# A change to a kernel

A Trainium2 kernel in Tile for eight cores. Each change is traced through the code before it is run; then its result is given, and at the end why.

## The inputs

From the reference program:

~~~python
D_MODEL = 1024
BATCH = 1
SEQ = 2048
DEPTH = 1
D_MIX = D_MODEL
D_CONV = D_MIX // 2
CONV_KERNEL = 31
D_GLA_V = D_MIX - D_CONV
D_GLA_K = D_GLA_V // 2
GLA_HEADS = 4
HEAD_K = D_GLA_K // GLA_HEADS
HEAD_V = D_GLA_V // GLA_HEADS
GATE_RANK = 16
GATE_TAU = 16.0
CHUNK = 64
D_FF = ((8 * D_MODEL + 3 * 256 - 1) // (3 * 256)) * 256
D_IN = 2 * D_CONV + 2 * D_GLA_K + 2 * D_GLA_V + GATE_RANK
EPS = 1e-6
kernel_name = "hybrid_conv_gla_adaln_block"
_drawn_inputs = setup_float32
def setup_float32(seed: int = 0) -> dict:
    key = jax.random.key(0)
    ks = jax.random.split(key, 20)
    f32 = jnp.float32
    def nrm(k, shape, scale):
        return jax.random.normal(k, shape, f32) * scale
    return {
        "x": nrm(ks[0], (BATCH, SEQ, D_MODEL), 1.0),
        "c": nrm(ks[1], (BATCH, D_MODEL), 1.0),
        "w_ada": nrm(ks[2], (DEPTH, D_MODEL, 6 * D_MODEL), D_MODEL ** -0.5),
        "b_ada": nrm(ks[3], (DEPTH, 6 * D_MODEL), 0.02),
        "g_mix": 1.0 + nrm(ks[4], (DEPTH, D_MODEL), 0.02),
        "w_in": nrm(ks[5], (DEPTH, D_MODEL, D_IN), D_MODEL ** -0.5),
        "conv_w": nrm(ks[6], (DEPTH, CONV_KERNEL, D_CONV), CONV_KERNEL ** -0.5),
        "conv_b": nrm(ks[7], (DEPTH, D_CONV), 0.02),
        "ln_g": 1.0 + nrm(ks[8], (DEPTH, D_CONV), 0.02),
        "ln_b": nrm(ks[9], (DEPTH, D_CONV), 0.02),
        "w_a2": nrm(ks[10], (DEPTH, GATE_RANK, D_GLA_K), GATE_RANK ** -0.5),
        "b_a2": nrm(ks[11], (DEPTH, D_GLA_K), 0.02),
        "gla_norm_g": 1.0 + nrm(ks[12], (DEPTH, HEAD_V), 0.02),
        "w_out": nrm(ks[13], (DEPTH, D_MIX, D_MODEL), D_MIX ** -0.5),
        "g_ffn": 1.0 + nrm(ks[14], (DEPTH, D_MODEL), 0.02),
        "w_ffn_in": nrm(ks[15], (DEPTH, D_MODEL, 2 * D_FF), D_MODEL ** -0.5),
        "w_ffn_out": nrm(ks[16], (DEPTH, D_FF, D_MODEL), D_FF ** -0.5),
        "w_ada_final": nrm(ks[17], (D_MODEL, 2 * D_MODEL), D_MODEL ** -0.5),
        "b_ada_final": nrm(ks[18], (2 * D_MODEL,), 0.02),
        "g_final": 1.0 + nrm(ks[19], (D_MODEL,), 0.02),
    }
def setup_float32(seed=0):
    import zlib
    import numpy as np
    out = dict(_drawn_inputs(seed))
    spreads = {}
    factors = {'g_mix': 4.868,
     'conv_b': 48.919,
     'ln_g': 64.0,
     'ln_b': 64.0,
     'b_a2': 8.0,
     'gla_norm_g': 8.0,
     'g_ffn': 15.584,
     'g_final': 9.499,
     'b_ada_final': 3.147}
    for name, (base, spread) in spreads.items():
        noise = np.random.default_rng([zlib.crc32(name.encode()), seed]).standard_normal(out[name].shape)
        drawn = base * np.exp(spread * noise) if base else spread * noise
        out[name] = __import__('jax').numpy.asarray(drawn.astype(out[name].dtype))
    for name, factor in factors.items():
        out[name] = (out[name] * factor).astype(out[name].dtype)
    return out
def setup_inputs():
    return {k: jnp.asarray(v).astype(jnp.bfloat16) for k, v in setup_float32(0).items()}
~~~

## The kernel

This version passes the check below. Parts that the changes do not touch are left out, as marked.

~~~python
import math
import ml_dtypes
import numpy as np
from concourse import bass, mybir
from concourse.libnrt import PhysicalAddress
from concourse.replica_groups import get_dma_mask_from_physical, logical_to_physical_core_id
F32 = mybir.dt.float32
BF = mybir.dt.bfloat16
I32 = mybir.dt.int32
ACT = mybir.ActivationFunctionType
ALU = mybir.AluOpType
ENG = mybir.EngineType
NR = 8
TOK = 256
D = 1024
KC = 8
HALO = 32
W = TOK + HALO
UW = W + 2
ZW = TOK + 28
DFF = 2816
NF = DFF // 128
EPS = 1e-6
O_CV, O_CG, O_Q, O_K, O_V, O_OG, O_A = 0, 512, 1024, 1280, 1536, 2048, 2560
CLAMP = 40.0 * 16.0
CORES = ("core_a", "core_b", "hbm")
SPLIT = 4
def input_shard_spec():
    return {
        "c": (None, CORES),
        "w_ada": (None, CORES, None),
        "w_ada_final": (CORES, None),
    }
def kernel(tc, ins, outs):
    nc = tc.nc
    G = [list(range(NR))]
# ... lines 37 to 40 left out
    cb_np[:, 256:288] = np.tile(np.eye(32), (4, 1))
# ... lines 42 to 53 left out
    V, S, P, PE, SP = nc.vector, nc.scalar, nc.gpsimd, nc.tensor, nc.sync
    def after(ins, dep):
        tc.add_manual_dep(ins.ins, dep.ins.name, mybir.DependencyInfo(mybir.DependencyClass.Sync, mybir.DependencyReason.DATA), reason="pace")
    def T(pool, shape, dt, name, **kw):
        return pool.tile(list(shape), dt, name=name, tag=kw.pop("tag", name), **kw)
# ... lines 59 to 63 left out
    ):
        def PS(shape, dt, tag, name):
            bufs = {"mm": 4, "tp": 2, "oo": 2}[tag]
            return ps.tile(list(shape), dt, name=name, tag=tag, bufs=bufs)
        def rsq(o, v, add, n):
            P.tensor_scalar(v, v, add, None, ALU.add)
            P.tensor_tensor(o, v, mhalf[:, 0:n], ALU.pow)
        bulk = []
        def load(o, i, deep=3, dep=None):
            d = SP.dma_start(out=o, in_=i)
            if dep is not None:
                after(d, dep)
            if len(bulk) >= deep:
                after(d, bulk[-deep])
            bulk.append(d)
        base_cm = tc.sbuf_pool(name="base", bufs=1)
# ... lines 80 to 82 left out
        V.memset(wina[:], 0.0)
        wada = [T(base, [128, 2048], BF, "wada%d" % i, tag="wada", bufs=3) for i in range(3)]
        cwz = T(base, [128, 16, 8], BF, "cwz")
        dgz = T(base, [128, 16, 8, 32], BF, "dgz")
        hT = T(base, [128, KC, W], BF, "hT")
        wa2 = T(base, [16, 256], BF, "wa2")
        gnb = T(base, [128, 128], BF, "gnb")
        evB = [T(cst, [36, 512], BF, "evB%d" % i) for i in range(3)]
        front_cm = tc.sbuf_pool(name="front", bufs=1)
        front = front_cm.__enter__()
        cstb = T(cst, [128, 804], BF, "cstb")
        ident, maskb, id32, sel4, selr = cstb[:, 0:128], cstb[:, 128:256], cstb[:, 256:288], cstb[0:36, 288:292], cstb[0:36, 292:804]
        ccol = T(cst, [128, 1], BF, "ccol")
        SP.dma_start(out=ccol[:], in_=ins["c"][0, :].unsqueeze(1))
        wadah = [wada[0][:].rearrange("p (j h c) -> p h j c", j=4, h=2)[:, h, :, :] for h in range(2)]
        wadav = [ins["w_ada"][0, :, 0:2048].rearrange("p (j h c) -> p h j c", j=4, h=2)[:, h, :, :] for h in range(2)]
        S.dma_start(out=wadah[0], in_=wadav[0])
        S.dma_start(out=ident, in_=cb_d[:, 0:128])
        pid = nc.sync.partition_id()
        xt = T(cst, [128, 2, D], BF, "xt")
        xh = T(front, [HALO, D], BF, "xh")
        xr = ins["x"][0, bass.ds(pid * TOK, TOK), :].rearrange("(b p) d -> p b d", p=128)
        SP.dma_start(out=xt[:, 0, :], in_=xr[:, 0, :])
        SP.dma_start(out=wadah[1], in_=wadav[1])
        SP.dma_start(out=xt[:, 1, :], in_=xr[:, 1, :])
# ... lines 108 to 117 left out
        S.activation(warm0[:], deps[:], ACT.Sqrt)
        SP.dma_start(out=prm[2:18, :], in_=ins["b_ada"][0, 0:2048].rearrange("(a b) -> a b", b=128))
        SP.dma_start(out=prm[18:26, :], in_=ins["g_mix"][0, :].rearrange("(a b) -> a b", b=128))
        SP.dma_start(out=prm[0:2, :], in_=ins["b_a2"][0, :].rearrange("(a b) -> a b", b=128))
        SP.dma_start(out=cstb[:, 128:804], in_=cb_d[:, 128:804])
        SP.dma_start(out=xh[:], in_=ins["x"][0, bass.ds((pid * TOK + (2048 - HALO)) % 2048, HALO), :])
        wv = ins["w_in"][0, :, :].rearrange("(k p) n -> p k n", p=128)
        def load_in(c0, c1, k0=0, k1=KC, dep=None):
            load(win[:, k0:k1, c0:c1], wv[:, k0:k1, c0:c1], dep=dep)
        load(wina[:, :, 0:16], wv[:, :, O_A: O_A + 16])
        rk = T(cst, [128, 16], F32, "rk")
        onesf = T(cst, [128, 256], F32, "onesf")
# ... lines 130 to 136 left out
        def mod_partial(w, name, dt, pool):
            p = PS([128, 512], F32, "mm", "pm_" + name)
            for j in range(4):
                PE.matmul(p[32 * j: 32 * j + 32, :], lhsT=cact[:], rhs=w[:, 512 * j: 512 * j + 512], start=True, stop=True, tile_position=(0, 32 * j))
            sb = T(pool, [128, 512], dt, "sm_" + name)
            return p, sb
        junk = T(front, [128, D], BF, "junk")
        junk2 = T(front, [128, D], BF, "junk2")
        rs = T(cst, [128, 3], F32, "rs")
        ssb = T(front, [128, 2], F32, "ssb")
        def x_half(b):
            V.tensor_tensor_reduce(junk2[:, 0:512], xt[:, b, 0:512], xt[:, b, 0:512], 1.0, D * EPS, ALU.mult, ALU.add, ss[:, 2 * b: 2 * b + 1])
            S.activation(junk[:, 0:512], xt[:, b, 512:1024], ACT.Square, accum_out=ssb[:, b:b + 1])
            S.activation(rs[:, 2 * b: 2 * b + 1], ssb[:, b:b + 1], ACT.Sqrt, bias=ss[:, 2 * b: 2 * b + 1])
# ... lines 151 to 153 left out
        def mod_a(h):
            for j in range(4):
                PE.matmul(pmA[32 * j: 32 * j + 32, 256 * h: 256 * h + 256], lhsT=cact[:], rhs=wadah[h][:, j, :], start=True, stop=True, tile_position=(0, 32 * j))
        def warm_up(n, w=512):
            p = PS([128, w], F32, "mm", "pwarm")
            for _ in range(n):
                PE.matmul(p[:], lhsT=onesm[:], rhs=wada[0][:, 0:w], start=True, stop=True)
        xn = T(front, [128, 2, D], BF, "xn")
        def x_norm(b):
            V.reciprocal(rs[:, 2 * b: 2 * b + 1], rs[:, 2 * b: 2 * b + 1])
            V.tensor_scalar(xn[:, b, :], xt[:, b, :], rs[:, 2 * b: 2 * b + 1], None, ALU.mult)
        mod_a(0)
        S.copy(smA[:, 0:256], pmA[:, 0:256])
# ... lines 167 to 169 left out
        smA_done = S.copy(smA[:, 256:512], pmA[:, 256:512])
        load_in(O_K, O_K + 256, dep=smA_done)
        SP.dma_start(out=wa2[:], in_=ins["w_a2"][0, :, :])
        load_in(O_V, O_V + 512, 0, 4)
        load_in(O_V, O_V + 512, 4, 8)
        with tc.collective(replica_groups=G, shared_outs=[evA[:]], sems=1) as cc:
            inc = cc.remote_dma_broadcast_einops(evA[:], smA[0:128:32, :], remote_sem=cc.sems[0], repeat="R p f -> S (R p) f")
            x_norm(0)
            x_half(1)
            S.activation(junk[0:HALO, :], xh[:], ACT.Square, accum_out=ss[0:HALO, 1:2])
            S.activation(rs[0:HALO, 1:2], ss[0:HALO, 1:2], ACT.Sqrt, bias=deps[0:HALO, :])
            cc.wait_inc(cc.sems[0], inc, acquire=[evA[:]])
        xnh = T(base, [HALO, D], BF, "xnh")
        prmT = T(cst, [128, 26], F32, "prmT")
        prm2T = T(cst, [128, 20], F32, "prm2T")
        cbT, lgT, lbT = (prm2T[:, a:a + 4] for a in (8, 12, 16))
        ba2T = prmT[:, 0:2]
        g32 = T(cst, [128, 16], F32, "g32")
        nb2 = T(cst, [128, 2], F32, "nb2")
        xT = [PS([128, 3, TOK], BF, "oo", "xT0"), PS([128, 3, TOK], BF, "oo", "xT1"), PS([128, 2, TOK], BF, "tp", "xT2")]
        def x_transpose(b):
            for k in range(KC):
                PE.transpose(xT[k // 3][:, k % 3, 128 * b: 128 * b + 128], xn[:, b, 128 * k: 128 * k + 128], ident)
        warm_up(2)
        x_transpose(0)
        pr0 = PS([128, 64], BF, "mm", "pr0")
        PE.transpose(pr0[:, 0:26], prm[:], ident[0:26, 0:26])
        x_norm(1)
        V.tensor_copy(prmT[:], pr0[:, 0:26])
        V.tensor_scalar(g32[:, 0:8], prmT[:, 18:26], 32.0, None, ALU.mult)
        mA = PS([128, 4, 4], F32, "mm", "mA")
        for cc_ in range(4):
            PE.matmul(mA[:, cc_, :], lhsT=evA[:, 128 * cc_: 128 * cc_ + 128], rhs=sel4[0:32, :], start=True, stop=True)
        mAs = T(cst, [128, 4, 4], F32, "mAs")
        V.tensor_tensor(mAs[:], mA[:].rearrange("p c j -> p j c"), prmT[:, 2:18].rearrange("p (j c) -> p j c", c=4), ALU.add)
        sh1 = mAs[:, 0:2, :].rearrange("p j c -> p (j c)")
        A1 = T(cst, [128, 8], F32, "A1")
        V.scalar_tensor_tensor(A1[:], mAs[:, 2:4, :].rearrange("p j c -> p (j c)"), 1.0, g32[:, 0:8], ALU.add, ALU.mult)
        warm_up(1)
        x_transpose(1)
        V.tensor_scalar(nb2[:], ba2T, -1.0, None, ALU.mult)
        KORD = (0, 3, 1, 4, 2, 5, 6, 7)
        for k in KORD:
            src = xT[k // 3][:, k % 3, :]
            if k // 3 != 1:
                V.tensor_scalar(hT[:, k, HALO:], src, A1[:, k:k + 1], sh1[:, k:k + 1], ALU.mult, ALU.add)
            else:
                S.activation(hT[:, k, HALO:], src, ACT.Identity, bias=sh1[:, k:k + 1], scale=A1[:, k:k + 1])
        V.reciprocal(rs[0:HALO, 1:2], rs[0:HALO, 1:2])
        V.tensor_scalar(xnh[:], xh[:], rs[0:HALO, 1:2], None, ALU.mult)
        def halo():
            xhT = PS([128, KC, HALO], BF, "tp", "xhT")
            for k in range(KC):
                PE.transpose(xhT[:, k, :], xnh[:, 128 * k: 128 * k + 128], ident[0:HALO, 0:HALO])
            return xhT
        def halo_evac(xhT):
            xhs = T(mid, [128, 2 * KC, HALO], F32, "xhs", tag="f2", bufs=2)[:, 0:KC, :]
            V.tensor_tensor(xhs, xhT[:], A1[:].unsqueeze(2).to_broadcast([128, KC, HALO]), ALU.mult)
            V.tensor_tensor(hT[:, :, 0:HALO], xhs, sh1.unsqueeze(2).to_broadcast([128, KC, HALO]), ALU.add)
        front_cm.__exit__(None, None, None)
        mid_cm = tc.sbuf_pool(name="mid", bufs=1)
        mid = mid_cm.__enter__()
        load_in(O_Q, O_Q + 256)
        prm2 = T(mid, [20, 128], BF, "prm2")
        cwr = T(mid, [128, 128], BF, "cwr2")
        P.memset(cwr[:], 0.0)
        SP.dma_start(out=cwr[0:124, :], in_=ins["conv_w"][0, :, :].rearrange("k (b c) -> (k b) c", c=128))
        SP.dma_start(out=prm2[0:8, :], in_=ins["g_ffn"][0, :].rearrange("(a b) -> a b", b=128))
        SP.dma_start(out=prm2[8:12, :], in_=ins["conv_b"][0, :].rearrange("(a b) -> a b", b=128))
        SP.dma_start(out=prm2[12:16, :], in_=ins["ln_g"][0, :].rearrange("(a b) -> a b", b=128))
        SP.dma_start(out=prm2[16:20, :], in_=ins["ln_b"][0, :].rearrange("(a b) -> a b", b=128))
        load(wada[1][:], ins["w_ada"][0, :, 2048:4096])
        load(wada[2][:], ins["w_ada"][0, :, 4096:6144])
        wada.append(T(base, [128, 2048], BF, "wada3", tag="wada", bufs=3))
        load(wada[3][:], ins["w_ada_final"][:, :])
        SP.dma_start(out=rk[:], in_=rank_d[bass.ds(pid, 1), :, :].rearrange("o p f -> p (o f)"))
        for h in range(2):
            load_in(O_CG + 256 * h, O_CG + 256 * h + 256)
            load_in(O_CV + 256 * h, O_CV + 256 * h + 256)
        for i in range(3):
            src = ins["b_ada_final"][:] if i == 2 else ins["b_ada"][0, 2048 * (i + 1): 2048 * (i + 2)]
            SP.dma_start(out=evB[i][32:36, :], in_=src.rearrange("(a b) -> a b", b=512))
        SP.dma_start(out=gnb[:], in_=ins["gla_norm_g"][0, :].partition_broadcast(128))
        load_in(O_OG, O_OG + 512, 0, 4)
        load_in(O_OG, O_OG + 512, 4, 8)
        gl = T(cst, [96, 512], BF, "gl")
        P.memset(gl[:], 0.0)
        wout = T(wgt, [128, KC, D], BF, "wout")
        wov = ins["w_out"][0, :, :].rearrange("(k p) n -> p k n", p=128)
        wfi = ins["w_ffn_in"][0, :, :].rearrange("(k p) n -> p k n", p=128)
        wg, wu = [], []
        def load_ffn(g, pool=wgt, tag="", bufs=3):
            a = T(pool, [128, KC, 256], BF, "wg%d" % g, tag="wg" + tag, bufs=bufs)
            b = T(pool, [128, KC, 256], BF, "wu%d" % g, tag="wu" + tag, bufs=bufs)
            load(a[:], wfi[:, :, g * 256: g * 256 + 256])
            load(b[:], wfi[:, :, DFF + g * 256: DFF + g * 256 + 256])
            wg.append(a)
            wu.append(b)
        def proj_T(col, m, n0, name):
            p = PS([128, W - n0], F32, "mm", name)
            for k in range(KC):
                PE.matmul(p[0:m, :], lhsT=win[:, k, col: col + m], rhs=hT[:, k, n0:], start=k == 0, stop=k == KC - 1)
            return p
        evG = T(mid, [128, NR, 260], BF, "evG")
        ccm = tc.collective(replica_groups=G, shared_outs=[evG[:]] + [e[0:32, :] for e in evB], sems=2)
        cc = ccm.__enter__()
        pa = PS([128, TOK], F32, "mm", "pa")
        pks = [PS([128, TOK], F32, "mm", "pk%d" % hp) for hp in range(2)]
        LAG = 2
        for i in range(KC + LAG):
            for p, m, col, j in ((pa, wina, 0, i), (pks[0], win, O_K, i - LAG), (pks[1], win, O_K + 128, i - LAG)):
                if 0 <= j < KC:
                    PE.matmul(p[:], lhsT=m[:, KORD[j], col: col + 128], rhs=hT[:, KORD[j], HALO:], start=j == 0, stop=j == KC - 1)
        aT = T(mid, [16, TOK], BF, "aT")
        S.copy(aT[:], pa[0:16, :])
        qs = T(mid, [128, 4, 128], BF, "qs")
        ks = T(mid, [128, 4, 128], BF, "ks")
        for hp in range(2):
            p = pks[hp]
            V.tensor_copy(ks[:, 2 * hp: 2 * hp + 2, :], p[:].rearrange("p (b t) -> p b t", b=2))
        zp = PS([128, 2, TOK], F32, "mm", "zp")
        for hp in range(2):
            PE.matmul(zp[:, hp, :], lhsT=wa2[:, 128 * hp: 128 * hp + 128], rhs=aT[:], start=True, stop=True)
        sp_ = T(mid, [128, 2, TOK], F32, "sp_")
        C = T(mid, [128, 4, 128], F32, "C")
        for hp in range(2):
            S.activation(sp_[:, hp, :], zp[:, hp, :], ACT.Softplus, bias=nb2[:, hp:hp + 1], scale=-1.0)
            V.tensor_tensor_scan(C[:, 2 * hp: 2 * hp + 2, :].rearrange("p a t -> p (a t)"), onesf[:], sp_[:, hp, :], 0.0, ALU.mult, ALU.add)
        warm = T(mid, [128, 1], F32, "warm")
        S.activation(warm[:], nb2[:, 0:1], ACT.Exp, scale=0.0)
        C4 = C[:].rearrange("p a (i t) -> p (a i) t", t=32)
        Cend = C[:].rearrange("p (h b) t -> p h b t", b=2)[:, :, :, 127]
        dU = T(mid, [128, 4, 128], F32, "dU", tag="f2", bufs=2)
        V.tensor_tensor(dU[:], C[:], C[:, :, 127:128].to_broadcast([128, 4, 128]), ALU.subtract)
        vv = T(mid, [128, 2, 512], BF, "vv")
        def proj_v(b):
            p = PS([128, 512], F32, "mm", "pv")
            for k in range(KC):
                PE.matmul(p[:], lhsT=hT[:, k, HALO + 128 * b: HALO + 128 * b + 128], rhs=win[:, k, O_V: O_V + 512], start=k == 0, stop=k == KC - 1)
            S.copy(vv[:, b, :], p[:])
        def proj_q(hp):
            p = proj_T(O_Q + 128 * hp, 128, HALO, "pq")
            S.activation(qs[:, 2 * hp: 2 * hp + 2, :], p[:].rearrange("p (b t) -> p b t", b=2), ACT.Copy, scale=0.125)
# ... lines 313 to 326 left out
        P.memset(Bs[:, 0:4:2, 0:1], 0.0)
        P.tensor_copy(Bs[:, :, 1:4], C[:, :, 31:127:32])
        P.tensor_copy(Bs[:, 1:4:2, 0:1], C[:, 0:4:2, 127:128])
        dI = T(mid, [128, 16, 32], F32, "dI")
        P.tensor_tensor(dI[:], C4, Bs[:].rearrange("p a (i o) -> p (a i) o", o=1).to_broadcast([128, 16, 32]), ALU.subtract)
        dB = T(mid, [128, 4, 128], F32, "dB")
        P.tensor_tensor(dB[:], C[:], Bs[:, :, 0:1].to_broadcast([128, 4, 128]), ALU.subtract)
        dm = T(mid, [128, 16, 32], F32, "dm", tag="f2", bufs=2)
        V.tensor_tensor(dm[:], C4, C4[:, :, 15:16].to_broadcast([128, 16, 32]), ALU.subtract)
        V.tensor_scalar(dm[:], dm[:], CLAMP, -CLAMP, ALU.min, ALU.max)
        xhT = halo()
        halo_evac(xhT)
        proj_v(1)
        em = T(mid, [128, 4, 128], BF, "em", tag="e1", bufs=2)
        ep = T(mid, [128, 4, 128], BF, "ep", tag="e1", bufs=2)
        dmf = dm[:].rearrange("p (a i) t -> p a (i t)", a=4)
        S.activation(em[:], dmf, ACT.Exp, scale=-1.0 / 16.0)
        S.activation(ep[:], dmf, ACT.Exp, scale=1.0 / 16.0)
        proj_q(0)
        pr2 = PS([128, 256], BF, "tp", "pr2")
        PE.transpose(pr2[:, 0:20], prm2[:], ident[0:20, 0:20])
        PE.transpose(pr2[:, 128:256], cwr[:], ident)
        V.tensor_copy(prm2T[:], pr2[:, 0:20])
        V.tensor_scalar(g32[:, 8:16], prm2T[:, 0:8], 32.0, None, ALU.mult)
        cwT = T(mid, [128, 128], BF, "cwT")
        V.tensor_scalar(cwT[:], pr2[:, 128:256], 0.5, None, ALU.mult)
        cw4 = cwT[:].rearrange("p (j s b) -> p s b j", s=4, b=4)
        cz4 = cwz[:].rearrange("p (b q) j -> p q b j", q=4)
        for s_ in range(4):
            for q in range(4):
                P.tensor_copy(cz4[32 * s_: 32 * s_ + 32, q, :, :], cw4[32 * q: 32 * q + 32, s_, :, :])
        kUtp = PS([128, 4, 128], BF, "tp", "kUtp")
        for a in range(4):
            PE.transpose(kUtp[:, a, :], kU[:, a, :], ident)
        kUt = T(mid, [128, 4, 128], BF, "kUt")
        V.tensor_copy(kUt[:], kUtp[:])
        dK = T(mid, [128, 4, 192], F32, "dK")
        koff = {1: 0, 2: 32, 3: 96}
        for i in range(1, 4):
            V.tensor_tensor(dK[:, :, koff[i]: koff[i] + 32 * i], C[:, :, 0: 32 * i], Bs[:, :, i:i + 1].to_broadcast([128, 4, 32 * i]), ALU.subtract)
        proj_q(1)
        smB, smB_done = [], []
        def mod_b(i):
            p, sb = mod_partial(wada[1 + i], "B%d" % i, BF, mid)
            smB_done.append(V.tensor_copy(sb[:], p[:]) if i % 2 else S.copy(sb[:], p[:]))
            smB.append(sb)
        Up = PS([128, 4, 128], F32, "oo", "Up")
        for hp in range(2):
            for b in range(2):
                for h2 in range(2):
                    hd = 2 * hp + h2
                    PE.matmul(Up[64 * h2: 64 * h2 + 64, 2 * hp + b, :], lhsT=kUt[:, 2 * hp + b, 64 * h2: 64 * h2 + 64], rhs=vv[:, b, 128 * hd: 128 * hd + 128], start=True, stop=True)
        mod_b(0)
        U0 = T(mid, [128, 2, 128], F32, "U0")
        V.tensor_copy(U0[:], Up[:].rearrange("p (h b) e -> p h b e", b=2)[:, :, 0, :])
        for hp in range(2):
            V.scalar_tensor_tensor(pay[:, 128 * hp: 128 * hp + 128], U0[:, hp, :], De[:, hp, 1:2], Up[:, 2 * hp + 1, :], ALU.mult, ALU.add)
        inc = cc.remote_dma_broadcast_einops(evG[:], pay[:], remote_sem=cc.sems[0], repeat="R p f -> S p R f")
        mod_b(1)
        mod_b(2)
        incb = 0
        for e, sb in zip(evB, smB):
            incb += cc.remote_dma_broadcast_einops(e[0:32, :], sb[0:128:32, :], remote_sem=cc.sems[1], repeat="R p f -> S (R p) f")
        def taps(eng, g0, n):
            eng.tensor_tensor(dgz[:, g0: g0 + n, :, :].rearrange("p g j c -> p (g j) c"), id32.unsqueeze(1).to_broadcast([128, 8 * n, 32]), cwz[:, g0: g0 + n, :].rearrange("p g j -> p (g j)").unsqueeze(2).to_broadcast([128, 8 * n, 32]), ALU.mult)
        ud = [nc.dram_tensor("ud%d" % h, [128, 2 * UW], BF, kind="Internal").ap() for h in range(2)]
        u = T(mid, [128, 4, UW], BF, "u")
        V.memset(u[:, :, W:UW], 0.0)
        Z = T(mid, [128, 16, ZW], BF, "Z")
        Z4 = Z[:].rearrange("p (b q) t -> p q b t", q=4)
        def conv_in(cb):
            pg = proj_T(O_CG + 128 * cb, 128, 0, "pcg")
            pc = proj_T(O_CV + 128 * cb, 128, 0, "pcv")
            tg = T(mid, [128, W], F32, "tg", bufs=2)
            S.activation(tg[:], pg[:], ACT.Tanh, scale=0.5)
            V.scalar_tensor_tensor(u[:, cb, 0:W], tg[:], 1.0, pc[:], ALU.add, ALU.mult)
        def z_out(h):
            V.tensor_scalar(u[:, 2 * h: 2 * h + 2, 0:HALO], u[:, 2 * h: 2 * h + 2, 0:HALO], rk[:, 8:9], None, ALU.mult)
            SP.dma_start(out=ud[h].rearrange("p (b t) -> p b t", b=2), in_=u[:, 2 * h: 2 * h + 2, :])
        def z_in(h):
            uv = ud[h].rearrange("(q c) (b t) -> c q b t", q=4, b=2)
            for s_ in range(4):
                SP.dma_start(out=Z[32 * s_: 32 * s_ + 32, 8 * h: 8 * h + 8, :].rearrange("c (b q) t -> c b q t", q=4), in_=uv[:, :, :, 2 + s_: 2 + s_ + ZW].rearrange("c q b t -> c b q t"))
        At = [T(mid, [128, 4, 128], BF, "At%d" % h2) for h2 in range(2)]
        for h2 in range(2):
            P.memset(At[h2][:], 0.0)
        Sb = T(mid, [128, 2, 2, 2, 128], BF, "Sb")
        P.memset(Sb[:], 0.0)
        qd = T(mid, [128, 4, 128], BF, "qd")
        kd = T(mid, [128, 4, 128], BF, "kd")
        qI = T(mid, [128, 4, 128], BF, "qI")
        qB = T(mid, [128, 4, 128], BF, "qB")
        eK = T(mid, [128, 4, 192], BF, "eK")
        kI = T(mid, [128, 4, 192], BF, "kI")
        V.tensor_tensor(qd[:], qs[:], em[:], ALU.mult)
        V.tensor_tensor(kd[:], ks[:], ep[:], ALU.mult)
        taps(P, 0, 4)
        cc.wait_inc(cc.sems[0], inc, acquire=[evG[:]])
        cc.wait_inc(cc.sems[1], incb, acquire=[e[0:32, :] for e in evB])
        ccm.__exit__(None, None, None)
        def load_wout(k, dep=None):
            load(wout[:, k:k + 2, :], wov[:, k:k + 2, :], dep=dep)
        conv_in(0)
        eI = T(mid, [128, 4, 128], BF, "eI", tag="e1", bufs=2)
        S.activation(eI[:], dI[:].rearrange("p (a i) t -> p a (i t)", a=4), ACT.Exp, scale=-1.0 / 16.0)
        S.activation(eK[:], dK[:], ACT.Exp, scale=1.0 / 16.0)
        V.tensor_tensor(qI[:], qs[:], eI[:], ALU.mult)
        for i in range(1, 4):
            V.tensor_tensor(kI[:, :, koff[i]: koff[i] + 32 * i], ks[:, :, 0: 32 * i], eK[:, :, koff[i]: koff[i] + 32 * i], ALU.mult)
        conv_in(1)
        z_out(0)
        load_wout(4)
        eB = T(mid, [128, 4, 128], BF, "eB", tag="e1", bufs=2)
        S.activation(eB[:], dB[:], ACT.Exp, scale=-1.0 / 16.0)
        V.tensor_tensor(qB[:], qs[:], eB[:], ALU.mult)
        Ctot = T(mid, [128, NR, 2], F32, "Ctot")
        V.tensor_tensor(Ctot[:], evG[:, :, 256:258], evG[:, :, 258:260], ALU.add)
        Tm = T(mid, [128, 2, 8], F32, "Tm")
        V.tensor_tensor(Tm[:].rearrange("p h r -> p r h"), Ctot[:], rk[:, 0:8].unsqueeze(2).to_broadcast([128, 8, 2]), ALU.mult)
        Pm = T(mid, [128, 2, 8], F32, "Pm")
        for hp in range(2):
            V.tensor_tensor_scan(Pm[:, hp, :], onesf[:, 0:8], Tm[:, hp, :], 0.0, ALU.mult, ALU.add)
        V.tensor_tensor(Tm[:], Pm[:], Pm[:, :, 7:8].to_broadcast([128, 2, 8]), ALU.subtract)
        Wr = T(mid, [128, 2, 8], F32, "Wr")
        S.activation(Wr[:], Tm[:], ACT.Exp, scale=1.0 / 16.0)
        taps(P, 4, 3)
        taps(P, 7, 3)
        conv_in(2)
        Wm = T(mid, [128, 8, 2], BF, "Wm")
        V.tensor_tensor(Wm[:].rearrange("p r h -> p h r"), Wr[:], rk[:, 0:8].unsqueeze(1).to_broadcast([128, 2, 8]), ALU.mult)
        taps(P, 10, 3)
        taps(P, 13, 3)
        V.tensor_scalar(gnb[:], gnb[:], math.sqrt(128.0), None, ALU.mult)
        prw = PS([96, 512], F32, "tp", "prw")
        for i in range(3):
            PE.matmul(prw[32 * i: 32 * i + 32, :], lhsT=selr[:, 0:512:16], rhs=evB[i][:], start=True, stop=True, tile_position=(0, 32 * i))
        rowf = T(cst, [96, 512], F32, "rowf")
        rowb = T(cst, [96, 512], BF, "rowb")
        rowg = T(cst, [96, 512], BF, "rowg")
        rowd = nc.dram_tensor("rowd", [4, D], BF, kind="Internal").ap()
        S.copy(rowb[:], prw[:])
        S.activation(rowf[64:96, :], prw[64:96, :], ACT.Copy, bias=32.0, scale=32.0)
        def row_store(i, src, r):
            SP.dma_start(out=rowd[i, :].rearrange("(a b) -> a b", b=512), in_=src[r: r + 16: 8, :])
        gt1 = T(cst, [128, D], BF, "gt1")
        row_store(0, rowb, 0)
        def rows_g():
            P.tensor_tensor(rowg[64:96, :], rowf[64:96, :], gl[64:96, :], ALU.mult)
        z_in(0)
        conv_in(3)
        z_out(1)
        SP.dma_start(out=gt1[:], in_=rowd[0, :].partition_broadcast(128))
        load(wout[:, 6:7, :], wov[:, 6:7, :])
        z_in(1)
        load(wout[:, 7:8, :], wov[:, 7:8, :])
        load_wout(0)
        load_wout(2)
        load_ffn(0)
        SP.dma_start(out=gl[80:96:8, :], in_=ins["g_final"][:].rearrange("(a b) -> a b", b=512))
        row_store(1, rowb, 48)
        row_store(2, rowb, 64)
        load_ffn(1)
        load_ffn(2)
        gt2 = T(cst, [128, D], BF, "gt2")
        SP.dma_start(out=gt2[:], in_=rowd[1, :].partition_broadcast(128))
        sg = T(mid, [128, 2, 512], BF, "sg")
        og_s = T(mid, [128, 2, 512], BF, "og_s", tag="dK")
        pog = {}
        def out_gate(b, k0=0, k1=KC):
            if not k0:
                pog[b] = PS([128, 512], F32, "mm", "pog")
            p = pog[b]
            for k in range(k0, k1):
                PE.matmul(p[:], lhsT=hT[:, k, HALO + 128 * b: HALO + 128 * b + 128], rhs=win[:, k, O_OG: O_OG + 512], start=k == 0, stop=k == KC - 1)
            if k1 < KC:
                return
            S.activation(og_s[:, b, :], p[:], ACT.Silu)
            if not b:
                gate_g(b)
        def gate_g(b):
            P.tensor_tensor(sg[:, b, :].rearrange("p (h e) -> p h e", e=128), og_s[:, b, :].rearrange("p (h e) -> p h e", e=128), gnb[:].unsqueeze(1).to_broadcast([128, 4, 128]), ALU.mult)
        mB = PS([128, 2, 4, 4], F32, "tp", "mB")
        for i in range(2):
            for cc_ in range(4):
                PE.matmul(mB[:, i, cc_, :], lhsT=evB[i][:, 128 * cc_: 128 * cc_ + 128], rhs=sel4, start=True, stop=True)
        mBs = T(cst, [128, 2, 4, 4], F32, "mBs")
        A2 = T(cst, [128, 8], F32, "A2")
        sh2 = mBs[:, 0, 2:4, :].rearrange("p j c -> p (j c)")
        V.tensor_copy(mBs[:], mB[:].rearrange("p i c j -> p i j c"))
        V.scalar_tensor_tensor(A2[:], mBs[:, 1, 0:2, :].rearrange("p j c -> p (j c)"), 1.0, g32[:, 8:16], ALU.add, ALU.mult)
        def fold(k, eng=P):
            eng.tensor_tensor(wout[:, k, :], wout[:, k, :], gt1[:], ALU.mult)
        S32 = T(mid, [128, 2, 128], F32, "S32")
        def s32(r):
            for hp in range(2):
                L = evG[:, r, 128 * hp: 128 * hp + 128]
                if r:
                    V.scalar_tensor_tensor(S32[:, hp, :], L, Wm[:, r, hp:hp + 1], S32[:, hp, :], ALU.mult, ALU.add)
                else:
                    V.tensor_scalar(S32[:, hp, :], L, Wm[:, r, hp:hp + 1], None, ALU.mult)
        for r in range(4):
            s32(r)
        fold(4)
        out_gate(0)
        osum = T(mid, [128, 2, 4], F32, "osum")
        orr = T(mid, [128, 2, 4], F32, "orr")
        yg = T(mid, [128, 2, 512], BF, "yg", tag="C")
        yT = T(cst, [128, KC, TOK], BF, "yT")
        o = [PS([128, 512], F32, "oo", "o%d" % b) for b in range(2)]
        sc = [PS([128, 4, 128], F32, "mm", "sc%d" % h2) for h2 in range(2)]
        for a in range(4):
            for i in range(4):
                c0 = 32 * i
                for h2 in range(2):
                    r0 = 64 * h2
                    PE.matmul(sc[h2][c0: c0 + 32, a, c0: c0 + 32], lhsT=kd[r0: r0 + 64, a, c0: c0 + 32], rhs=qd[r0: r0 + 64, a, c0: c0 + 32], start=True, stop=True, tile_position=(r0, c0))
        for i in range(1, 4):
            for a in range(4):
                c0 = 32 * i
                for h2 in range(2):
                    r0 = 64 * h2
                    PE.matmul(sc[h2][0: c0, a, c0: c0 + 32], lhsT=kI[r0: r0 + 64, a, koff[i]: koff[i] + c0], rhs=qI[r0: r0 + 64, a, c0: c0 + 32], start=True, stop=True, tile_position=(r0, 0))
        for h2 in range(2):
            for i in range(4):
                c0, n = 32 * i, 32 * i + 32
                V.tensor_tensor(At[h2][0:n, :, c0: c0 + 32], sc[h2][0:n, :, c0: c0 + 32], maskb[0:n, c0: c0 + 32].unsqueeze(1).to_broadcast([n, 4, 32]), ALU.mult)
        for r in range(4, 7):
            s32(r)
        def state(h2):
            r = slice(64 * h2, 64 * h2 + 64)
            S.copy(Sb[r, 0, :, h2, :], S32[r, :, :])
            for hp in range(2):
                V.scalar_tensor_tensor(Sb[r, 1, hp, h2, :], S32[r, hp, :], De[r, hp, 0:1], U0[r, hp, :], ALU.mult, ALU.add)
        def gla_norm(b):
            for hd in range(4):
                V.scalar_tensor_tensor(yg[:, b, 128 * hd: 128 * hd + 128], o[b][:, 128 * hd: 128 * hd + 128], orr[:, b, hd:hd + 1], sg[:, b, 128 * hd: 128 * hd + 128], ALU.mult, ALU.mult)
        tpy = {}
        def gla_tp(b):
            tpy[b] = PS([128, 4, 128], BF, "tp", "tpy")
            for hd in range(4):
                PE.transpose(tpy[b][:, hd, :], yg[:, b, 128 * hd: 128 * hd + 128], ident)
        def gla_copy(b):
            (V.tensor_copy if b else S.copy)(yT[:, 4:8, 128 * b: 128 * b + 128], tpy[b][:])
        uc = T(mid, [128, 2, 4, 128], BF, "uc", tag="sp_")
        dc = T(mid, [128, 2, 4, 128], BF, "dc", tag="dI")
        d2 = T(mid, [128, 2, 4, 128], BF, "d2", tag="dB")
        lr = T(mid, [128, 2], F32, "lr")
        lv = T(mid, [128, 2], F32, "lv")
        def conv(b, cb):
            p = PS([128, 128], F32, "mm", "pcv2")
            for j in range(8):
                for q in range(4):
                    PE.matmul(p[32 * q: 32 * q + 32, :], lhsT=dgz[:, 4 * cb + q, j, :], rhs=Z[:, 4 * cb + q, 128 * b + 4 * j: 128 * b + 4 * j + 128], start=j == 0, stop=j == 7, tile_position=(0, 32 * q))
            S.activation(uc[:, b, cb, :], p[:], ACT.Identity, bias=cbT[:, cb:cb + 1])
        def gla_inter(b):
            for hp in range(2):
                PE.matmul(o[b][:, 256 * hp: 256 * hp + 256], lhsT=qB[:, 2 * hp + b, :], rhs=Sb[:, b, hp, :, :].rearrange("p h e -> p (h e)"), start=False, stop=hp == 1)
            for hd in range(4):
                oj = T(mid, [128, 128], BF, "oj", bufs=2)
                S.activation(oj[:], o[b][:, 128 * hd: 128 * hd + 128], ACT.Square, accum_out=osum[:, b, hd:hd + 1])
            rsq(orr[:, b, :], osum[:, b, :], 128.0 * EPS, 4)
        pmean, pr_ = [], []
        def ln_mean(b):
            p = PS([128, 128], F32, "mm", "pmean")
            for cb in range(4):
                PE.matmul(p[:], lhsT=onesm[:], rhs=uc[:, b, cb, :], start=cb == 0, stop=cb == 3)
            pmean.append(p)
        def ln_diff(b):
            p = pmean[b]
            V.tensor_tensor(dc[:, b, :, :], uc[:, b, :, :], p[:].unsqueeze(1).to_broadcast([128, 4, 128]), ALU.subtract)
            S.activation(d2[:, b, :, :], dc[:, b, :, :], ACT.Square)
        def ln_var(b):
            p = PS([128, 1], F32, "mm", "pvar")
            for cb in range(4):
                PE.matmul(p[:], lhsT=d2[:, b, cb, :], rhs=onesm[:, 0:1], start=cb == 0, stop=cb == 3)
            V.tensor_scalar(lv[:, b:b + 1], p[:], EPS, None, ALU.add)
            P.tensor_tensor(lr[:, b:b + 1], lv[:, b:b + 1], mhalf[:, 0:1], ALU.pow)
        def ln_out(b):
            p = PS([128, 128], F32, "mm", "prs")
            dgr = T(mid, [128, 128], F32, "dgr", bufs=2)
            V.tensor_scalar(dgr[:], ident, lr[:, b:b + 1], None, ALU.mult)
            PE.matmul(p[:], lhsT=onesf[:, 0:128], rhs=dgr[:], start=True, stop=True)
            pr_.append(p)
        def ln_act(b):
            p = pr_[b]
            tn = PS([128, 4, 128], F32, "oo", "tn")
            V.tensor_tensor(tn[:], dc[:, b, :, :], p[:].unsqueeze(1).to_broadcast([128, 4, 128]), ALU.mult)
            for cb in range(4):
                S.activation(yT[:, cb, 128 * b: 128 * b + 128], tn[:, cb, :], ACT.Silu, bias=lbT[:, cb:cb + 1], scale=lgT[:, cb:cb + 1])
        pm = {}
        def mix(b, k0, *hh, ks=range(4)):
            for h in hh or range(2):
                if k0:
                    pm[b, h] = PS([128, 512], F32, "mm", "pmix")
                for k in (k0 + i for i in ks):
                    PE.matmul(pm[b, h][:], lhsT=yT[:, k, 128 * b: 128 * b + 128], rhs=wout[:, k, 512 * h: 512 * h + 512], start=k == 4, stop=k == 3)
        for b in range(2):
            conv(b, 0)
# ... lines 625 to 630 left out
        fold(5, V)
        out_gate(1, 0, 4)
        gla_inter(0)
        conv(0, 2)
# ... lines 635 to 640 left out
        gla_norm(0)
        out_gate(1, 4, 8)
        conv(1, 2)
        ln_var(0)
# ... lines 645 to 663 left out
        def resid(b, h):
            hs = slice(512 * h, 512 * h + 512)
            V.tensor_tensor(x2[:, b, hs], pm[b, h][:], xt[:, b, hs], ALU.add)
        def resid_sq(b, h, dve=False):
            hs = slice(512 * h, 512 * h + 512)
            jk = T(cst, [128, 512], BF, "jk", bufs=2)
            if dve:
                V.tensor_tensor_reduce(jk[:], x2[:, b, hs], x2[:, b, hs], 1.0, 0.0, ALU.mult, ALU.add, ss2[:, b, h:h + 1])
            else:
                S.activation(jk[:], x2[:, b, hs], ACT.Square, accum_out=ss2[:, b, h:h + 1])
# ... lines 674 to 683 left out
        mix(1, 4)
        mid_cm.__exit__(None, None, None)
        base_cm.__exit__(None, None, None)
        late_cm = tc.sbuf_pool(name="late", bufs=1, reuse_waits="tile")
        late = late_cm.__enter__()
# ... lines 689 to 691 left out
        wfoB = T(late, [128, 8, D], BF, "wfoB")
        wfov = ins["w_ffn_out"][0, :, :].rearrange("(k p) n -> p k n", p=128)
        def wrow(r, n):
            return wfoA[:, r:r + n, :] if r < 14 else wfoB[:, r - 14: r - 14 + n, :]
        def load_out(a, b):
            for r in range(a, b, 2):
                load(wrow(r, 2), wfov[:, r:r + 2, :])
        load_out(0, 6)
        h2T = T(late, [128, KC, TOK], BF, "h2T")
# ... lines 701 to 703 left out
        def norm2a(b):
            V.tensor_scalar(v2[:, b:b + 1], ss2[:, b, 0:1], ss2[:, b, 1:2], D * EPS, ALU.add, ALU.add)
            P.tensor_tensor(r2[:, b:b + 1], v2[:, b:b + 1], mhalf[:, 0:1], ALU.pow)
            V.tensor_scalar(hn[b][:, 0:512], x2[:, b, 0:512], r2[:, b:b + 1], None, ALU.mult)
            if b:
                V.tensor_scalar(hn[b][:, 512:1024], x2[:, b, 512:1024], r2[:, b:b + 1], None, ALU.mult)
            else:
                S.activation(hn[b][:, 512:1024], x2[:, b, 512:1024], ACT.Copy, scale=r2[:, b:b + 1])
        KORD2 = (0, 5, 1, 6, 2, 7, 3, 4)
        def norm2b(b):
            tph = [PS([128, 5, 128], BF, "tp", "tph%d" % i) for i in range(2)]
            for k in range(KC):
                PE.transpose(tph[k // 5][:, k % 5, :], hn[b][:, 128 * k: 128 * k + 128], ident)
            for k in KORD2:
                src, dst = tph[k // 5][:, k % 5, :], h2T[:, k, 128 * b: 128 * b + 128]
                if k < 5:
                    V.tensor_scalar(dst, src, A2[:, k:k + 1], sh2[:, k:k + 1], ALU.mult, ALU.add)
                else:
                    S.activation(dst, src, ACT.Identity, bias=sh2[:, k:k + 1], scale=A2[:, k:k + 1])
        at = T(late, [128, NF, TOK], BF, "at")
        def ffn(f, t0, t1):
            g, c0, n = f // 2, 128 * (f % 2), t1 - t0
            pg = PS([128, n], F32, "mm", "pg")
            pu = PS([128, n], F32, "mm", "pu")
            for i, k in enumerate(KORD2):
                PE.matmul(pg[:], lhsT=wg[g][:, k, c0: c0 + 128], rhs=h2T[:, k, t0:t1], start=i == 0, stop=i == KC - 1)
            for k in range(KC):
                PE.matmul(pu[:], lhsT=wu[g][:, k, c0: c0 + 128], rhs=h2T[:, k, t0:t1], start=k == 0, stop=k == KC - 1)
            sl = T(late, [128, TOK], F32, "sl", bufs=3)
            S.activation(sl[:, 0:n], pg[:], ACT.Silu)
            V.tensor_tensor(at[:, f, t0:t1], sl[:, 0:n], pu[:], ALU.mult)
# ... lines 735 to 765 left out
        PIECES = ((0, 64), (64, 64), (128, 64), (192, 32), (224, 32))
# ... lines 767 to 774 left out
        for nq in (2, 4):
# ... lines 776 to 778 left out
            for i, dst in ((3, gfs[nq]), (2, shs[nq])):
                for q in range(nq):
                    SP.dma_start(out=dst[n * q: n * q + n, :], in_=rowd[i, w * q: w * q + w].partition_broadcast(n))
        rsel = {2: T(late, [128, 128], F32, "rsel2"), 4: T(late, [128, 128], F32, "rsel4")}
        def last_layouts():
            for i in range(2):
                P.tensor_tensor(rsel[2][:, 64 * i: 64 * i + 64], ident[:, 0:64], ident[:, 64:128], ALU.add)
            P.tensor_copy(rsel[4][:].rearrange("p (a c) -> p a c", c=32), id32.unsqueeze(1).to_broadcast([128, 4, 32]))
# ... lines 787 to 792 left out
        lands = [T(late, [128, NR, 8 * n], BF, "land%d" % i) if n == 64 else T(late, [128, NR, 256], BF, "land%d" % i, tag="wgx" if i == 3 else "wux", bufs=3) for i, (_, n) in enumerate(PIECES)]
        def send(cc, i, src):
            for arm in tc.SwitchCoreId([ENG.Pool], n=128):
                me = arm.logical % NR
                if me:
                    dst = PhysicalAddress.from_phys(logical_to_physical_core_id(arm.logical - me, arm.node_id_4), node_id=arm.node_id_4)
                    cc.remote_dma(lands[i][:, me, :], src, remote_sem=cc.sems[i], pid=dst.pnc, routing_id=dst.rid, dma_engine_mask=get_dma_mask_from_physical(arm.pa.phys, dst.phys))
        def store(cc):
            for arm in tc.SwitchCoreId([ENG.Pool, ENG.SP], n=128):
                if arm.logical % NR:
# ... lines 803 to 807 left out
                for i, (t0, n) in enumerate(PIECES):
                    land, w = lands[i], 8 * n
                    cc.wait_inc(cc.sems[i], tot, acquire=[land[:, 1:, :]])
                    for q in range(128 // n):
                        SP.dma_start(out=out[0, :, q * w: q * w + w].rearrange("(r t) d -> t r d", r=NR)[t0: t0 + n, :, :], in_=land[n * q: n * q + n, :, :])
        r3 = {}
        def finish_piece(i):
            nq = 128 // PIECES[i][1]
            r3[i] = T(late, [128, 1], F32, "r3_%d" % i)
            pss = PS([128, 1], F32, "tp", "pss")
            PE.matmul(pss[:], lhsT=rsel[nq][:], rhs=ss3[i][:], start=True, stop=True)
            S.activation(r3[i][:], pss[:], ACT.Sqrt, bias=deps[:])
            V.reciprocal(r3[i][:], r3[i][:])
        def send_piece(cc, i):
            nq = 128 // PIECES[i][1]
            yo = lands[i][:, 0, :]
            V.scalar_tensor_tensor(yo, xres[i][:], r3[i][:], shs[nq][:], ALU.mult, ALU.add)
            send(cc, i, yo)
        ss3 = [T(late, [128, 1], F32, "ss3_%d" % i) for i in range(len(PIECES))]
        with tc.collective(replica_groups=G, shared_outs=[l[:, 1:, :] for l in lands], sems=len(PIECES)) as cc:
            cc.wait_entry_barrier(synchronizes=[l[:, 1:, :] for l in lands])
            for i, (t0, n) in enumerate(PIECES):
                w, nq = 8 * n, 128 // n
                x3 = xres[i]
                p = PS([128, w], F32, "mm", "pfo")
                for f in range(NF):
                    for q in range(nq):
                        PE.matmul(p[n * q: n * q + n, :], lhsT=at[:, f, t0: t0 + n], rhs=wrow(f, 1)[:, 0, w * q: w * q + w], start=f == 0, stop=f == NF - 1, tile_position=(0, n * q))
                    if i and f == (6 if n == 64 else 10):
                        finish_piece(i - 1)
                        if i < len(PIECES) - 1:
                            send_piece(cc, i - 1)
                V.tensor_tensor(x3[:], p[:], x3[:], ALU.add)
                if i == len(PIECES) - 1:
                    send_piece(cc, i - 1)
                jk = T(cst, [128, 512], BF, "jk", bufs=2)
                S.activation(jk[:, 0:w], x3[:], ACT.Square, accum_out=ss3[i][:])
                V.tensor_tensor(x3[:], x3[:], gfs[nq][:], ALU.mult)
            finish_piece(len(PIECES) - 1)
            send_piece(cc, len(PIECES) - 1)
            store(cc)
        late_cm.__exit__(None, None, None)
~~~

## The check

Each version is built for the chip and then run in the instruction-level simulator with its race detector on. The run must end, and the outputs must be finite and agree with the reference within bounds. A version can fail by a data race, a semaphore race, a deadlock, NaN or inf, wrong values, a read of memory that it has not written, or a refusal by the build. The simulator fills memory that was never written with NaN and refuses most reads of bytes that still belong to an earlier tile. Tile gives a tile its slot at its first write; tiles of one tag take their slots in the order in which the code first writes them, while other ready work may be reordered; a deadlock over slots is found when the kernel is built. The race detector takes semaphore waits and drains, with what follows from them, as order. Queue order serves between TensorE's matmuls and transposes, except in the row-tile case below; on another engine it does not order a compute instruction's write after an earlier compute instruction's read, whatever the distance. It also counts as data races, when nothing orders them, two engines on one PSUM bank and 32-partition quadrant, reads included; two matmuls from different row tiles of one tiling mode into one bank and quadrant; and two Pool instructions in which different Q7 cores both read or both write the same 16 partitions, the cores being counted from each operand's start partition. A wait on an engine's compute instruction covers its earlier compute instructions. Most reads of SBUF or PSUM bytes last written under another tensor's name are refused, padding included.

## Change 1, to the kernel above

~~~diff
--- before.py
+++ after.py
@@ -230,6 +230,10 @@
         mid_cm = tc.sbuf_pool(name="mid", bufs=1)
         mid = mid_cm.__enter__()
         load_in(O_Q, O_Q + 256)
+        def load_conv(h):
+            load_in(O_CG + 256 * h, O_CG + 256 * h + 256)
+            load_in(O_CV + 256 * h, O_CV + 256 * h + 256)
+        load_conv(0)
         prm2 = T(mid, [20, 128], BF, "prm2")
         cwr = T(mid, [128, 128], BF, "cwr2")
         P.memset(cwr[:], 0.0)
@@ -238,20 +242,17 @@
         SP.dma_start(out=prm2[8:12, :], in_=ins["conv_b"][0, :].rearrange("(a b) -> a b", b=128))
         SP.dma_start(out=prm2[12:16, :], in_=ins["ln_g"][0, :].rearrange("(a b) -> a b", b=128))
         SP.dma_start(out=prm2[16:20, :], in_=ins["ln_b"][0, :].rearrange("(a b) -> a b", b=128))
-        load(wada[1][:], ins["w_ada"][0, :, 2048:4096])
+        load(wada[1][:], ins["w_ada"][0, :, 2048:4096], deep=4)
         load(wada[2][:], ins["w_ada"][0, :, 4096:6144])
         wada.append(T(base, [128, 2048], BF, "wada3", tag="wada", bufs=3))
         load(wada[3][:], ins["w_ada_final"][:, :])
         SP.dma_start(out=rk[:], in_=rank_d[bass.ds(pid, 1), :, :].rearrange("o p f -> p (o f)"))
-        for h in range(2):
-            load_in(O_CG + 256 * h, O_CG + 256 * h + 256)
-            load_in(O_CV + 256 * h, O_CV + 256 * h + 256)
+        load_conv(1)
         for i in range(3):
             src = ins["b_ada_final"][:] if i == 2 else ins["b_ada"][0, 2048 * (i + 1): 2048 * (i + 2)]
             SP.dma_start(out=evB[i][32:36, :], in_=src.rearrange("(a b) -> a b", b=512))
         SP.dma_start(out=gnb[:], in_=ins["gla_norm_g"][0, :].partition_broadcast(128))
         load_in(O_OG, O_OG + 512, 0, 4)
-        load_in(O_OG, O_OG + 512, 4, 8)
         gl = T(cst, [96, 512], BF, "gl")
         P.memset(gl[:], 0.0)
         wout = T(wgt, [128, KC, D], BF, "wout")
@@ -376,17 +377,11 @@
                 for h2 in range(2):
                     hd = 2 * hp + h2
                     PE.matmul(Up[64 * h2: 64 * h2 + 64, 2 * hp + b, :], lhsT=kUt[:, 2 * hp + b, 64 * h2: 64 * h2 + 64], rhs=vv[:, b, 128 * hd: 128 * hd + 128], start=True, stop=True)
-        mod_b(0)
         U0 = T(mid, [128, 2, 128], F32, "U0")
         V.tensor_copy(U0[:], Up[:].rearrange("p (h b) e -> p h b e", b=2)[:, :, 0, :])
         for hp in range(2):
             V.scalar_tensor_tensor(pay[:, 128 * hp: 128 * hp + 128], U0[:, hp, :], De[:, hp, 1:2], Up[:, 2 * hp + 1, :], ALU.mult, ALU.add)
         inc = cc.remote_dma_broadcast_einops(evG[:], pay[:], remote_sem=cc.sems[0], repeat="R p f -> S p R f")
-        mod_b(1)
-        mod_b(2)
-        incb = 0
-        for e, sb in zip(evB, smB):
-            incb += cc.remote_dma_broadcast_einops(e[0:32, :], sb[0:128:32, :], remote_sem=cc.sems[1], repeat="R p f -> S (R p) f")
         def taps(eng, g0, n):
             eng.tensor_tensor(dgz[:, g0: g0 + n, :, :].rearrange("p g j c -> p (g j) c"), id32.unsqueeze(1).to_broadcast([128, 8 * n, 32]), cwz[:, g0: g0 + n, :].rearrange("p g j -> p (g j)").unsqueeze(2).to_broadcast([128, 8 * n, 32]), ALU.mult)
         ud = [nc.dram_tensor("ud%d" % h, [128, 2 * UW], BF, kind="Internal").ap() for h in range(2)]
@@ -420,13 +415,19 @@
         kI = T(mid, [128, 4, 192], BF, "kI")
         V.tensor_tensor(qd[:], qs[:], em[:], ALU.mult)
         V.tensor_tensor(kd[:], ks[:], ep[:], ALU.mult)
+        def load_wout(k, dep=None):
+            load(wout[:, k:k + 2, :], wov[:, k:k + 2, :], dep=dep)
+        conv_in(0)
+        mod_b(0)
+        mod_b(1)
+        mod_b(2)
+        incb = 0
+        for e, sb in zip(evB, smB):
+            incb += cc.remote_dma_broadcast_einops(e[0:32, :], sb[0:128:32, :], remote_sem=cc.sems[1], repeat="R p f -> S (R p) f")
         taps(P, 0, 4)
         cc.wait_inc(cc.sems[0], inc, acquire=[evG[:]])
         cc.wait_inc(cc.sems[1], incb, acquire=[e[0:32, :] for e in evB])
         ccm.__exit__(None, None, None)
-        def load_wout(k, dep=None):
-            load(wout[:, k:k + 2, :], wov[:, k:k + 2, :], dep=dep)
-        conv_in(0)
         eI = T(mid, [128, 4, 128], BF, "eI", tag="e1", bufs=2)
         S.activation(eI[:], dI[:].rearrange("p (a i) t -> p a (i t)", a=4), ACT.Exp, scale=-1.0 / 16.0)
         S.activation(eK[:], dK[:], ACT.Exp, scale=1.0 / 16.0)
@@ -435,7 +436,8 @@
             V.tensor_tensor(kI[:, :, koff[i]: koff[i] + 32 * i], ks[:, :, 0: 32 * i], eK[:, :, koff[i]: koff[i] + 32 * i], ALU.mult)
         conv_in(1)
         z_out(0)
-        load_wout(4)
+        load_in(O_OG, O_OG + 512, 4, 8)
+        z_in(0)
         eB = T(mid, [128, 4, 128], BF, "eB", tag="e1", bufs=2)
         S.activation(eB[:], dB[:], ACT.Exp, scale=-1.0 / 16.0)
         V.tensor_tensor(qB[:], qs[:], eB[:], ALU.mult)
@@ -457,6 +459,8 @@
         taps(P, 10, 3)
         taps(P, 13, 3)
         V.tensor_scalar(gnb[:], gnb[:], math.sqrt(128.0), None, ALU.mult)
+        conv_in(3)
+        z_out(1)
         prw = PS([96, 512], F32, "tp", "prw")
         for i in range(3):
             PE.matmul(prw[32 * i: 32 * i + 32, :], lhsT=selr[:, 0:512:16], rhs=evB[i][:], start=True, stop=True, tile_position=(0, 32 * i))
@@ -472,13 +476,9 @@
         row_store(0, rowb, 0)
         def rows_g():
             P.tensor_tensor(rowg[64:96, :], rowf[64:96, :], gl[64:96, :], ALU.mult)
-        z_in(0)
-        conv_in(3)
-        z_out(1)
-        SP.dma_start(out=gt1[:], in_=rowd[0, :].partition_broadcast(128))
-        load(wout[:, 6:7, :], wov[:, 6:7, :])
+        load_wout(4)
         z_in(1)
-        load(wout[:, 7:8, :], wov[:, 7:8, :])
+        load_wout(6)
         load_wout(0)
         load_wout(2)
         load_ffn(0)
@@ -528,6 +528,7 @@
             s32(r)
         fold(4)
         out_gate(0)
+        S.dma_start(out=gt1[:], in_=rowd[0, :].partition_broadcast(128))
         osum = T(mid, [128, 2, 4], F32, "osum")
         orr = T(mid, [128, 2, 4], F32, "orr")
         yg = T(mid, [128, 2, 512], BF, "yg", tag="C")
~~~

### Trace

1. Hunks in order.
 - Hunk 1 defines `load_conv(h)` and issues `load_conv(0)` right after the `O_Q` load (`win`, columns O_CG and O_CV, 256 each).
 - Hunk 2 gives `wada[1]` `deep=4`, moves the second conv pair into `load_conv(1)`, and removes the second half of the `O_OG` load.
 - Hunk 3 removes `mod_b(0..2)` and the three `evB` broadcasts from around the `pay` broadcast.
 - Hunk 4 puts `load_wout`, `conv_in(0)`, `mod_b(0..2)` and the broadcasts before `taps(P, 0, 4)` and the two waits (tag "mm", `cc.sems[1]`).
 - Hunk 5 replaces `load_wout(4)` by the `O_OG` half k=4..8 and `z_in(0)`.
 - Hunk 6 puts `conv_in(3)` and `z_out(1)` before `prw`.
 - Hunk 7 removes that block's old copy, the SP load of `gt1` and the two one-row `wout` loads; it adds `load_wout(4)` and `load_wout(6)`.
 - Hunk 8 adds `S.dma_start(out=gt1[:], in_=rowd[0, :].partition_broadcast(128))` after `out_gate(0)`.

2. Are all `win` columns still loaded before use? `load_conv(0)` covers 512..767 and 0..255; `load_conv(1)` covers 768..1023 and 256..511. `conv_in(0)` reads O_CG+0..127 and O_CV+0..127, and `conv_in(3)` reads O_CG+384..511 and O_CV+384..511, both loaded earlier in the text. The `O_OG` halves are k=0..3 early and k=4..7 after `z_out(0)`; the first reader is `out_gate(0)`, later still. Closed.

3. Does `deep=4` index badly or cross? `if len(bulk) >= deep: after(d, bulk[-deep])` looks back at an earlier load only, so every such edge points backward. `wada[3]` takes the slot of `wada[0]` (bufs=3), whose readers `mod_a` and `warm_up` all stand earlier in the text. No cycle comes from these lines.

4. `conv_in(0)` now runs inside the collective. It reads `hT[:, :, 0:]`, whose halo columns `halo_evac(xhT)` wrote before. It writes `u[:, 0, 0:W]`, disjoint from `V.memset(u[:, :, W:UW], 0.0)`. Its two "mm" tiles of 288 fp32 columns are 1152 bytes, one bank each, and are freed by `tg` and the `u` multiply. `mod_b` then takes one "mm" tile each, freed by its copy to `sb`. Four slots suffice in code order.

5. Semaphores: does `incb` still match? The loop over `zip(evB, smB)` sees three filled entries, since `mod_b(0..2)` precede it, and `cc.wait_inc(cc.sems[1], incb, ...)` follows. `cc.sems[0]` carries only `evG`. The counts are unchanged.

6. Convolution store and load: `z_out(0)` needs `u` blocks 0 and 1 from `conv_in(0)` and `conv_in(1)`, both earlier; `z_in(0)` reads `ud[0]` after it. `conv_in(2)` and `conv_in(3)` precede `z_out(1)`, and `z_in(1)` comes after. `Z` is allocated before both. These hold as tracked reads after writes.

7. `wout` rows: `load_wout(4)` writes 4 and 5, `load_wout(6)` writes 6 and 7, then 0..3. All eight rows are written before `fold(4)`, so that operand of the fold is sound.

8. The other operand is `gt1`. Who writes it before its first read? The tile is made by `gt1 = T(cst, [128, D], BF, "gt1")`, which writes nothing. Its only printed write was `SP.dma_start(out=gt1[:], in_=rowd[0, :].partition_broadcast(128))`, which hunk 7 removes. The text after that runs `load_wout(4)`, `z_in(1)`, the `wout` and FFN loads, `gt2`, `mB`, the `s32` loop, then `fold(4)`, `out_gate(0)` and only then the new `S.dma_start`.

9. Could `fold` defer its read? `def fold(k, eng=P): eng.tensor_tensor(wout[:, k, :], wout[:, k, :], gt1[:], ALU.mult)` emits the Pool instruction when called. `out_gate(0)` contains no write of `gt1`. The region from the tile's creation to `fold(4)` is entirely printed, so no left-out line can fill it.

10. Could dependency tracking turn the order round? The read precedes the write in the code, so the tracked relation makes the DMA wait for the fold, not the fold for the DMA. All 128 x 1024 bf16 elements of `gt1` are therefore read unwritten on every core, and at that point the tile has not had a first write to give it a slot. The other `fold` seen, `fold(5, V)`, stands after the DMA and is fine.

11. Legality of the new DMA itself: ScalarE's queue issues HWDGE copies, source and destination are both bf16, and `rowd[0]` was stored by `row_store(0, rowb, 0)` earlier. It is legal, merely one call too late.

12. The moved loads, the collective and the convolution close. The fault is `fold(4)` reading `gt1` ahead of its only write, certain on every schedule. The forecast is a refused read of never-written memory; a builder refusal of the unslotted read is the lesser alternative, and NaN in `wout` row 4 would only be the consequence.

Verdict before the run: it reads memory that it has not written, or goes out of bounds (chance of passing: 3 in 100).

### Result

The version read memory that it had not written, or went out of bounds.

~~~text
concourse.bass_interp.WorkerFailure: Worker process crashed during simulation: 1 (exit code 1), 2 (exit code 1), 3 (exit code 1), 4 (exit code 1), 5 (exit code 1), 6 (exit code 1), 7 (exit code 1), 8 (exit code 1)
Worker 1 raised RuntimeError: Attempt to read data for sbuf tensor gt1_642 (id: 106) accessed memory that's uninitialized
(The other workers' errors are in this exception's `raised`, and on stderr.)
~~~

## Trying a fix

Steps 8 to 10 found this fault: `gt1_642` in the message is the tile `gt1`, read uninitialized by `fold(4)`; workers 1 to 8 all crashed. A repair must write `gt1` before that call. Moving only the ScalarE load keeps its new queue and late place.

~~~diff
--- before.py
+++ after.py
@@ -527,7 +527,7 @@
         for r in range(4):
             s32(r)
+        S.dma_start(out=gt1[:], in_=rowd[0, :].partition_broadcast(128))
         fold(4)
         out_gate(0)
-        S.dma_start(out=gt1[:], in_=rowd[0, :].partition_broadcast(128))
         osum = T(mid, [128, 2, 4], F32, "osum")
         orr = T(mid, [128, 2, 4], F32, "orr")
~~~

The load now precedes `fold(4)` in the code, so the fold waits for all of `gt1`, and the load waits for `row_store(0, rowb, 0)`. No tile is added and no count changes. ScalarE may wait for that store before the `out_gate(0)` activation, but the store needs nothing later, so no cycle arises. The remaining risk is a second fault in the moved convolution, collective or loads that the crash hid; the trace found none. Chance of passing: 86 in 100.

The patched version passed the check.

The pass confirms that a load of `gt1` placed ahead of `fold(4)` removes the fault; the patched version was not run on a chip. The patch cures it by the tracked read after write. It gives up only the place of the load after the `out_gate(0)` activation on the ScalarE queue, and keeps that queue and the other moves. By the code, moving `fold(4)` below the load would mend it too.

## Why change 1 failed

The rule is from the check: a read needs an earlier write. Tile takes the dependences between accesses to one tile from the order in which the code makes them, so a later load can only be made to wait for the read. In the passing kernel before the change, the SP load stood before `fold(4)`.

A chip would be harmed (not run): by the code, rows of `wout` at k=4 would be multiplied by whatever bytes lay in that SBUF range, and `mix` uses them.

The trace in hindsight. Step 8 decided it, and steps 9 and 10 closed the ways out, a deferred read and a reversed dependency. The result settles the doubt left in step 12: the build accepted the read, and the simulator refused it before any NaN. The patched version keeps the other moves and passes, which agrees with steps 2 to 7 and with the legality of the load in step 11. Step 11 miscounts its place: the load stood two calls too late, behind both `fold(4)` and `out_gate(0)`.

To carry over. When a change moves a write of a tile later in the code, list every read that needs what it writes, the calls of helpers included, and check that each stands after the write in the code.
